# Decode attention tail: PSUM bank layout of the per-sequence output matmuls, their copy into o_lat, and the PE/DVE handshake before the value up-projection

A Trainium2 kernel in raw Bass, reviewed for correctness before it was run.

## The reference

~~~python
import jax, jax.numpy as jnp
from jax import lax
import numpy as np
D_MODEL = 1024
BATCH = 1
SEQ = 1024
DEPTH = 2
DEC_BATCH = 8
DEC_SEQ = 4
PAST_LEN = 4096
PAGE_SIZE = 128
EPS = 1e-6
POOL_GROUPS = 4
POOL_GC = 64
POOL_W = POOL_GROUPS * POOL_GC
POOL_WINDOWS = (2, 4, 8, 16)
POOL_BUF = 15
MLA_H = 8
Q_LORA = 256
KV_LORA = 128
NOPE = 64
ROPE_DIM = 32
V_DIM = 64
MLA_W = MLA_H * V_DIM
ROPE_BASE = 10000.0
MLA_SCALE = (NOPE + ROPE_DIM) ** -0.5
Q_BLOCK = 128
GLA_H = 4
GLA_DK = 32
GLA_DV = 64
GLA_W = GLA_H * GLA_DV
GATE_RANK = 16
GATE_TAU = 16.0
GLA_CHUNK = 64
IN_WIDTHS = (POOL_W, Q_LORA, KV_LORA, ROPE_DIM, GLA_H * GLA_DK, GLA_H * GLA_DK, GLA_W, GATE_RANK, GLA_W)
IN_SPLITS = tuple(int(s) for s in np.cumsum(IN_WIDTHS)[:-1])
P_IN = sum(IN_WIDTHS)
MIX_W = POOL_W + MLA_W + GLA_W
N_MEM = 256
X_H = 4
X_HD = 128
X_W = X_H * X_HD
N_GROUPS = 4
EXP_PER_GROUP = 8
N_EXPERTS = N_GROUPS * EXP_PER_GROUP
TOP_K = 2
D_EXPERT = 256
MOE_BLOCK = 128
kernel_name = 'hybrid_pool_mla_gla_hiermoe_step'
def rmsnorm(x, g):
    xf = x.astype(jnp.float32)
    y = xf * lax.rsqrt(jnp.mean(xf * xf, axis=-1, keepdims=True) + EPS)
    return (y * g.astype(jnp.float32)).astype(x.dtype)
def rope(x, pos):
    half = ROPE_DIM // 2
    inv = ROPE_BASE ** (-jnp.arange(half, dtype=jnp.float32) * 2.0 / ROPE_DIM)
    ang = pos.astype(jnp.float32)[:, None] * inv[None, :]
    shape = (1, ang.shape[0]) + (1,) * (x.ndim - 3) + (half,)
    c = jnp.cos(ang).reshape(shape)
    s = jnp.sin(ang).reshape(shape)
    xf = x.astype(jnp.float32)
    x1, x2 = xf[..., :half], xf[..., half:]
    return jnp.concatenate([x1 * c - x2 * s, x1 * s + x2 * c], axis=-1).astype(x.dtype)
def pool_mixer(u, u_prev, pos0, w_pool, pool_scale):
    B, T, _ = u.shape
    ue = jnp.concatenate([u_prev.astype(u.dtype), u], axis=1).astype(jnp.float32)
    cs = jnp.concatenate([jnp.zeros((B, 1, POOL_W), jnp.float32), jnp.cumsum(ue, axis=1)], axis=1)
    end = cs[:, POOL_BUF + 1:POOL_BUF + 1 + T]
    cnt_pos = pos0 + jnp.arange(T) + 1
    parts = []
    for g, w in enumerate(POOL_WINDOWS):
        ch = slice(g * POOL_GC, (g + 1) * POOL_GC)
        start = cs[:, POOL_BUF + 1 - w:POOL_BUF + 1 - w + T, ch]
        cnt = jnp.minimum(cnt_pos, w).astype(jnp.float32)
        parts.append((end[..., ch] - start) / cnt[None, :, None])
    pooled = jnp.concatenate(parts, axis=-1) - u.astype(jnp.float32)
    mixed = jnp.einsum('btgc,gcd->btgd', pooled.reshape(B, T, POOL_GROUPS, POOL_GC), w_pool.astype(jnp.float32))
    y = (mixed.reshape(B, T, POOL_W) * pool_scale.astype(jnp.float32)).astype(u.dtype)
    return y, ue[:, -POOL_BUF:].astype(u.dtype)
def mla_attend(q_lat, q_pe, kc, kr, q_pos, k_pos):
    B, T, H, C = q_lat.shape
    qb = Q_BLOCK if T % Q_BLOCK == 0 else T
    n = T // qb
    def block(args):
        ql, qp, pq = args
        s = (jnp.einsum('bthc,blc->bhtl', ql, kc) + jnp.einsum('bthr,blr->bhtl', qp, kr)).astype(jnp.float32) * MLA_SCALE
        s = jnp.where(k_pos[None, None, None, :] <= pq[None, None, :, None], s, -jnp.inf)
        p = jax.nn.softmax(s, axis=-1).astype(kc.dtype)
        return jnp.einsum('bhtl,blc->bthc', p, kc)
    def split(a):
        return a.reshape((B, n, qb) + a.shape[2:]).swapaxes(0, 1)
    out = lax.map(block, (split(q_lat), split(q_pe), q_pos.reshape(n, qb)))
    return out.swapaxes(0, 1).reshape(B, T, H, C)
def gla(q, k, v, log_a, s0):
    B, T, H, DK = q.shape
    DV = v.shape[-1]
    C = GLA_CHUNK if T % GLA_CHUNK == 0 else T
    n = T // C
    def chunks(a):
        return a.astype(jnp.float32).reshape(B, n, C, H, a.shape[-1]).transpose(1, 0, 3, 2, 4)
    qc = chunks(q) * (DK ** -0.5)
    kc, vc, gc = chunks(k), chunks(v), chunks(log_a)
    causal = jnp.tril(jnp.ones((C, C), dtype=bool))[None, None, :, :, None]
    def step(S, inp):
        qb, kb, vb, gb = inp
        b = jnp.cumsum(gb, axis=2)
        o_inter = jnp.einsum('bhtk,bhkv->bhtv', qb * jnp.exp(b), S)
        decay = jnp.exp(jnp.where(causal, b[:, :, :, None, :] - b[:, :, None, :, :], -jnp.inf))
        att = jnp.einsum('bhtsk,bhsk->bhts', qb[:, :, :, None, :] * decay, kb)
        o_intra = jnp.einsum('bhts,bhsv->bhtv', att, vb)
        b_last = b[:, :, -1:, :]
        S = jnp.exp(b_last[:, :, 0, :])[..., None] * S + jnp.einsum('bhsk,bhsv->bhkv', kb * jnp.exp(b_last - b), vb)
        return S, o_inter + o_intra
    S, o = lax.scan(step, s0.astype(jnp.float32), (qc, kc, vc, gc))
    return o.transpose(1, 0, 3, 2, 4).reshape(B, T, H, DV), S
def token_mixer(h, pos0, pool_prev, gla_s0, ckv_past, kpe_past, lw):
    B, T, _ = h.shape
    pos = pos0 + jnp.arange(T, dtype=jnp.int32)
    u, cq, ckv, kpe, gq, gk, gv, ga, go = jnp.split(h @ lw['w_in'], IN_SPLITS, axis=-1)
    ya, pool_new = pool_mixer(u, pool_prev, pos0, lw['w_pool'], lw['pool_scale'])
    q = (rmsnorm(cq, lw['g_qn']) @ lw['w_uq']).reshape(B, T, MLA_H, NOPE + ROPE_DIM)
    q_lat = jnp.einsum('bthn,chn->bthc', q[..., :NOPE], lw['w_uk'])
    q_pe = rope(q[..., NOPE:], pos)
    ckv = rmsnorm(ckv, lw['g_kvn'])
    kpe = rope(kpe, pos)
    if ckv_past is None:
        keys_c, keys_r, k_pos = ckv, kpe, pos
    else:
        keys_c = jnp.concatenate([ckv_past, ckv.astype(ckv_past.dtype)], axis=1)
        keys_r = jnp.concatenate([kpe_past, kpe.astype(kpe_past.dtype)], axis=1)
        k_pos = jnp.concatenate([jnp.arange(ckv_past.shape[1], dtype=jnp.int32), pos])
    o_lat = mla_attend(q_lat, q_pe, keys_c, keys_r, pos, k_pos)
    yb = jnp.einsum('bthc,chv->bthv', o_lat, lw['w_uv']).reshape(B, T, MLA_W).astype(h.dtype)
    log_a = jax.nn.log_sigmoid((ga @ lw['w_gk2'] + lw['b_gk']).astype(jnp.float32)) / GATE_TAU
    o, s_new = gla(gq.reshape(B, T, GLA_H, GLA_DK), gk.reshape(B, T, GLA_H, GLA_DK),
                   gv.reshape(B, T, GLA_H, GLA_DV), log_a.reshape(B, T, GLA_H, GLA_DK), gla_s0)
    gate = jax.nn.silu(go.astype(jnp.float32)).reshape(B, T, GLA_H, GLA_DV)
    yc = (rmsnorm(o, lw['g_gla']) * gate).reshape(B, T, GLA_W).astype(h.dtype)
    y = jnp.concatenate([ya, yb, yc], axis=-1) @ lw['w_out']
    return y, pool_new, ckv, kpe, s_new.astype(h.dtype)
def cross_attn(h, mk, mv, w_xq, w_xo):
    B, T, _ = h.shape
    q = (h @ w_xq).reshape(B, T, X_H, X_HD)
    s = jnp.einsum('bthd,bmhd->bhtm', q, mk).astype(jnp.float32) * (X_HD ** -0.5)
    p = jax.nn.softmax(s, axis=-1).astype(mv.dtype)
    o = jnp.einsum('bhtm,bmhd->bthd', p, mv).reshape(B, T, X_W)
    return (o @ w_xo).astype(h.dtype)
def hier_moe(h, w_rg, b_rg, w_re, b_re, w_eg, w_eu, w_ed):
    B, T, D = h.shape
    n = B * T
    x2 = h.reshape(n, D)
    g_logit = (x2 @ w_rg).astype(jnp.float32) + b_rg.astype(jnp.float32)
    g_sel = jnp.argmax(g_logit, axis=-1)
    g_w = jnp.take_along_axis(jax.nn.softmax(g_logit, axis=-1), g_sel[:, None], axis=1)[:, 0]
    e_logit = ((x2 @ w_re).astype(jnp.float32) + b_re.astype(jnp.float32)).reshape(n, N_GROUPS, EXP_PER_GROUP)
    e_logit = jnp.take_along_axis(e_logit, g_sel[:, None, None], axis=1)[:, 0]
    top_p, top_i = lax.top_k(jax.nn.softmax(e_logit, axis=-1), TOP_K)
    gates = g_w[:, None] * top_p / jnp.sum(top_p, axis=-1, keepdims=True)
    expert = (g_sel[:, None] * EXP_PER_GROUP + top_i).reshape(-1).astype(jnp.int32)
    s = n * TOP_K
    order = jnp.argsort(expert)
    e_sorted = expert[order]
    counts = jnp.bincount(expert, length=N_EXPERTS)
    starts = jnp.cumsum(counts) - counts
    pcounts = (counts + MOE_BLOCK - 1) // MOE_BLOCK * MOE_BLOCK
    pends = jnp.cumsum(pcounts)
    pstarts = pends - pcounts
    dest_sorted = (pstarts[e_sorted] + jnp.arange(s) - starts[e_sorted]).astype(jnp.int32)
    dest = jnp.zeros((s,), jnp.int32).at[order].set(dest_sorted)
    n_blocks = -(-s // MOE_BLOCK) + N_EXPERTS
    rows = jnp.zeros((n_blocks * MOE_BLOCK, D), h.dtype).at[dest].set(x2[jnp.arange(s) // TOP_K])
    block_e = jnp.minimum(jnp.searchsorted(pends, jnp.arange(n_blocks) * MOE_BLOCK, side='right'), N_EXPERTS - 1)
    def expert_block(args):
        xb, e = args
        hid = jax.nn.silu(xb @ w_eg[e]) * (xb @ w_eu[e])
        return hid @ w_ed[e]
    out = lax.map(expert_block, (rows.reshape(n_blocks, MOE_BLOCK, D), block_e)).reshape(-1, D)
    y_slot = out[dest].reshape(n, TOP_K, D).astype(jnp.float32)
    y = jnp.einsum('nkd,nk->nd', y_slot, gates)
    return y.astype(h.dtype).reshape(B, T, D)
def layer(x, pos0, pool_prev, gla_s0, ckv_past, kpe_past, mem_k, mem_v, lw):
    y, pool_new, ckv_new, kpe_new, s_new = token_mixer(rmsnorm(x, lw['g_mix']), pos0, pool_prev, gla_s0, ckv_past, kpe_past, lw)
    x = x + y
    x = x + cross_attn(rmsnorm(x, lw['g_x']), mem_k, mem_v, lw['w_xq'], lw['w_xo'])
    x = x + hier_moe(rmsnorm(x, lw['g_ffn']), lw['w_rg'], lw['b_rg'], lw['w_re'], lw['b_re'], lw['w_eg'], lw['w_eu'], lw['w_ed'])
    return x, pool_new, ckv_new, kpe_new, s_new
def setup_inputs(seed: int = 0) -> dict:
    key = jax.random.key(seed)
    ks = iter(jax.random.split(key, 48))
    def nrm(shape, scale=1.0):
        return jax.random.normal(next(ks), shape, jnp.float32) * scale
    def gain(shape):
        return 1.0 + 0.02 * jax.random.normal(next(ks), shape, jnp.float32)
    n_pages = PAST_LEN // PAGE_SIZE
    n_used = DEC_BATCH * n_pages
    n_phys = n_used + n_used // 4
    L = DEPTH
    return {
        'x_prompt': nrm((BATCH, SEQ, D_MODEL)),
        'x_sample': nrm((DEC_BATCH, DEC_SEQ, D_MODEL)),
        'mem_prompt': nrm((BATCH, N_MEM, D_MODEL)),
        'cache_ckv': nrm((L, n_phys, PAGE_SIZE, KV_LORA)),
        'cache_kpe': nrm((L, n_phys, PAGE_SIZE, ROPE_DIM)),
        'page_table': jax.random.permutation(next(ks), n_phys)[:n_used].reshape(DEC_BATCH, n_pages).astype(jnp.int32),
        'state_pool': nrm((L, DEC_BATCH, POOL_BUF, POOL_W), 0.5),
        'state_gla': nrm((L, DEC_BATCH, GLA_H, GLA_DK, GLA_DV), 0.5),
        'cache_mem_k': nrm((L, DEC_BATCH, N_MEM, X_H, X_HD)),
        'cache_mem_v': nrm((L, DEC_BATCH, N_MEM, X_H, X_HD)),
        'g_mix': gain((L, D_MODEL)),
        'w_in': nrm((L, D_MODEL, P_IN), D_MODEL ** -0.5),
        'w_pool': nrm((L, POOL_GROUPS, POOL_GC, POOL_GC), POOL_GC ** -0.5),
        'pool_scale': gain((L, POOL_W)),
        'g_qn': gain((L, Q_LORA)),
        'w_uq': nrm((L, Q_LORA, MLA_H * (NOPE + ROPE_DIM)), Q_LORA ** -0.5),
        'g_kvn': gain((L, KV_LORA)),
        'w_uk': nrm((L, KV_LORA, MLA_H, NOPE), KV_LORA ** -0.5),
        'w_uv': nrm((L, KV_LORA, MLA_H, V_DIM), KV_LORA ** -0.5),
        'w_gk2': nrm((L, GATE_RANK, GLA_H * GLA_DK), GATE_RANK ** -0.5),
        'b_gk': nrm((L, GLA_H * GLA_DK), 0.1),
        'g_gla': gain((L, GLA_DV)),
        'w_out': nrm((L, MIX_W, D_MODEL), MIX_W ** -0.5),
        'g_x': gain((L, D_MODEL)),
        'g_mem': gain((L, D_MODEL)),
        'w_xq': nrm((L, D_MODEL, X_W), D_MODEL ** -0.5),
        'w_xk': nrm((L, D_MODEL, X_W), D_MODEL ** -0.5),
        'w_xv': nrm((L, D_MODEL, X_W), D_MODEL ** -0.5),
        'w_xo': nrm((L, X_W, D_MODEL), X_W ** -0.5),
        'g_ffn': gain((L, D_MODEL)),
        'w_rg': nrm((L, D_MODEL, N_GROUPS), D_MODEL ** -0.5),
        'b_rg': nrm((L, N_GROUPS), 0.01),
        'w_re': nrm((L, D_MODEL, N_EXPERTS), D_MODEL ** -0.5),
        'b_re': nrm((L, N_EXPERTS), 0.01),
        'w_eg': nrm((L, N_EXPERTS, D_MODEL, D_EXPERT), D_MODEL ** -0.5),
        'w_eu': nrm((L, N_EXPERTS, D_MODEL, D_EXPERT), D_MODEL ** -0.5),
        'w_ed': nrm((L, N_EXPERTS, D_EXPERT, D_MODEL), D_EXPERT ** -0.5),
        'g_final': gain((D_MODEL,)),
    }
def reference(x_prompt, x_sample, mem_prompt, cache_ckv, cache_kpe, page_table, state_pool, state_gla,
              cache_mem_k, cache_mem_v, g_mix, w_in, w_pool, pool_scale, g_qn, w_uq, g_kvn, w_uk, w_uv,
              w_gk2, b_gk, g_gla, w_out, g_x, g_mem, w_xq, w_xk, w_xv, w_xo, g_ffn, w_rg, b_rg, w_re, b_re,
              w_eg, w_eu, w_ed, g_final):
    B = x_prompt.shape[0]
    DB = x_sample.shape[0]
    past_len = page_table.shape[1] * cache_ckv.shape[2]
    xp, xs = x_prompt, x_sample
    ckv_p, kpe_p, pool_p, gla_p, mk_p, mv_p = [], [], [], [], [], []
    ckv_s, kpe_s, pool_s, gla_s = [], [], [], []
    for l in range(DEPTH):
        lw = {'g_mix': g_mix[l], 'w_in': w_in[l], 'w_pool': w_pool[l], 'pool_scale': pool_scale[l],
              'g_qn': g_qn[l], 'w_uq': w_uq[l], 'g_kvn': g_kvn[l], 'w_uk': w_uk[l], 'w_uv': w_uv[l],
              'w_gk2': w_gk2[l], 'b_gk': b_gk[l], 'g_gla': g_gla[l], 'w_out': w_out[l],
              'g_x': g_x[l], 'w_xq': w_xq[l], 'w_xo': w_xo[l], 'g_ffn': g_ffn[l],
              'w_rg': w_rg[l], 'b_rg': b_rg[l], 'w_re': w_re[l], 'b_re': b_re[l],
              'w_eg': w_eg[l], 'w_eu': w_eu[l], 'w_ed': w_ed[l]}
        mem_n = rmsnorm(mem_prompt, g_mem[l])
        mk = (mem_n @ w_xk[l]).reshape(B, N_MEM, X_H, X_HD)
        mv = (mem_n @ w_xv[l]).reshape(B, N_MEM, X_H, X_HD)
        pool0 = jnp.zeros((B, POOL_BUF, POOL_W), xp.dtype)
        gla0 = jnp.zeros((B, GLA_H, GLA_DK, GLA_DV), jnp.float32)
        xp, pn, cn, kn, sn = layer(xp, 0, pool0, gla0, None, None, mk, mv, lw)
        ckv_p.append(cn); kpe_p.append(kn); pool_p.append(pn); gla_p.append(sn); mk_p.append(mk); mv_p.append(mv)
        ckv_past = cache_ckv[l][page_table].reshape(DB, past_len, KV_LORA)
        kpe_past = cache_kpe[l][page_table].reshape(DB, past_len, ROPE_DIM)
        xs, pn, cn, kn, sn = layer(xs, past_len, state_pool[l], state_gla[l], ckv_past, kpe_past,
                                   cache_mem_k[l], cache_mem_v[l], lw)
        ckv_s.append(cn); kpe_s.append(kn); pool_s.append(pn); gla_s.append(sn)
    y_prompt = rmsnorm(xp, g_final)
    y_sample = rmsnorm(xs, g_final)
    return (y_prompt, y_sample,
            jnp.stack(ckv_p), jnp.stack(kpe_p), jnp.stack(pool_p), jnp.stack(gla_p), jnp.stack(mk_p), jnp.stack(mv_p),
            jnp.stack(ckv_s), jnp.stack(kpe_s), jnp.stack(pool_s), jnp.stack(gla_s))
_drawn_inputs = setup_inputs
def setup_inputs(seed=0):
    import zlib
    import numpy as np
    out = dict(_drawn_inputs(seed))
    spreads = {}
    factors = {'cache_kpe': 4.471, 'g_qn': 5.203, 'g_x': 4.65, 'g_mem': 2.834, 'g_final': 2.711}
    for name, (base, spread) in spreads.items():
        noise = np.random.default_rng([zlib.crc32(name.encode()), seed]).standard_normal(out[name].shape)
        drawn = base * np.exp(spread * noise) if base else spread * noise
        out[name] = __import__('jax').numpy.asarray(drawn.astype(out[name].dtype))
    for name, factor in factors.items():
        out[name] = (out[name] * factor).astype(out[name].dtype)
    return out
~~~

## The kernel before

This version failed with a data race:

~~~text
PsumBankConflict: PSUM bank conflict (core 0): PE WRITE(ps) and the earlier PE WRITE(ps) both use PSUM bank 4, partitions 0-31, and nothing orders them: the earlier instruction is PE instruction #2050 and engine PE is only synchronized with PE instructions through #2048. PSUM collision: two Tensor Engine matmuls from different row tiles (stationary operands at SBUF partitions 0 and 32, tiling mode 32x128) write the same PSUM bank quadrant (partitions 0-127 and 0-127) without ordering. The PE array runs different row tiles of one tiling mode concurrently; on trn2 this is NRT error 1004 (PSUM_COLLISION) at 4 or more fp32 columns per matmul and silently wrong sums at 1-2 columns. Order the two with a semaphore wait, or put them on different banks. (neuron-cc's scheduler fences such pairs, in a pass concourse does not run; Tile serializes the accesses to each PSUM bank.)
Prior Instruction I-2604 :  PE Matmult out=[dt.float32@ps_set+2048:[[4096, 128], [1, 32]]] in=[dt.float32@arena_set+30336:[[36592, 32], [1, 32]], dt.float32@arena_set+36448:[[36592, 32], [1, 128]]] start_tensor_calc=False stop_tensor_calc=True tile_size=(32, 128) tile_position=(0, 0) 
Current Instruction I-2606 :  PE Matmult out=[dt.float32@ps_set+2080:[[4096, 128], [1, 32]]] in=[dt.float32@arena_set+1201280:[[36592, 32], [1, 32]], dt.float32@arena_set+1207392:[[36592, 32], [1, 128]]] start_tensor_calc=False stop_tensor_calc=True tile_size=(32, 128) tile_position=(32, 0) 
~~~

Parts that the change does not touch are left out, as marked.

~~~python
from contextlib import ExitStack
import numpy as np
import concourse.bass as bass
from concourse import mybir
F32 = mybir.dt.float32
I32 = mybir.dt.int32
U8 = mybir.dt.uint8
ALU = mybir.AluOpType
ACT = mybir.ActivationFunctionType
AX = mybir.AxisListType.X
P = 128
DEPTH, D, SEQ, DB, DT = 2, 1024, 1024, 8, 4
KT = D // P
ND = DB * DT
TOK = SEQ + ND
NCH = 3
CH = TOK // NCH
NT = SEQ // P
EPS = 1e-6
H, NOPE, ROPE, VD = 8, 64, 32, 64
QK = NOPE + ROPE
MLA_SCALE = float(QK) ** -0.5
GH, GK, GV = 4, 32, 64
GW = GH * GV
LEVELS = (64, 32, 16, 8, 4, 2, 1)
POOL_BUF = 15
WINDOWS = (2, 4, 8, 16)
PAGES, PAGE = 32, 128
PAST = PAGES * PAGE
KROW = 32
BLK = PAST // P
XH, XHD, NMEM = 4, 128, 256
X_SCALE = float(XHD) ** -0.5
NG, EPG, NE, DE = 4, 8, 32, 256
CAP = 128
OVER = 16
NBLK = NE + OVER
WE = KT * 2 * DE + DE // P * D
NR = NG + NE
NEG = -1e30
SCRATCH = 6640
DSPLIT = 5
NSLOT = 3
NPHYS = 320
NXQ = (NT + 1) * P
LOG_SCALE = float(np.log(GK ** -0.5))
IN_MT, OUT_MT, XK_MT, XQ_MT, XO_MT = 8, 8, 4, 4, 8
RING = 4
RING_USES = IN_MT + OUT_MT + XK_MT + XQ_MT + XO_MT // 2
# ... lines 50 to 56 left out
NCONST = _at
# ... lines 58 to 63 left out
NVEC = _at
# ... lines 65 to 102 left out
def build(nc, ins, outs):
    with ExitStack() as ctx:
        def sb(name, shape, dt=F32):
            return ctx.enter_context(nc.sbuf_tensor(name, shape, dt))
        sems = []
        def sem(name):
            s = ctx.enter_context(nc.semaphore(name))
# ... lines 110 to 117 left out
        W = KT * TOK
# ... lines 119 to 122 left out
        slots = nc.dram_tensor("slots", [NBLK * CAP, D], F32).ap()
        arena = sb("arena", [P, 3 * W + (NT + 1) * 512 + SCRATCH])
        ps = ctx.enter_context(nc.psum_tensor("ps", [P, 8, 512], F32))
# ... lines 126 to 133 left out
        MIX, XN, PR, VG = 0, W, 2 * W, 3 * W
        SC = 3 * W + (NT + 1) * 512
# ... lines 136 to 178 left out
        NL = len(LEVELS) + 1
# ... lines 180 to 193 left out
        HB = BLK // 2
        ct, k4 = view(XN + NSLOT * 5120, 2, HB, P), view(XN + NSLOT * 5120 + 4096, 2, 512)
        pd, pdt = view(XN + NSLOT * 5120 + 5120, 2 * 512), view(S2, 2, 512)
        o_part, o_lat = view(S2 + 1024, DB, P), view(S2 + 2048, H, DB, DT)
        p_new, w_sel = view(S2 + 2304, DB, ND), view(S2 + 2560, DB, ND)
        ckv_rep, pn_t, pn_w = view(SC + 256, 4, ND), view(SC + 384, 2, ND), view(SC + 448, DB, ND)
# ... lines 200 to 216 left out
        R = SC + 288 + NXQ
# ... lines 218 to 232 left out
        slots_clear = ctx.enter_context(nc.semaphore("slots_clear"))
        next_layer = ctx.enter_context(nc.semaphore("next_layer"))
        setup = ctx.enter_context(nc.semaphore("setup"))
        y_stored = ctx.enter_context(nc.semaphore("y_stored"))
# ... lines 237 to 242 left out
        lin_done, lin_evac = sem("lin_done"), sem("lin_evac")
        act_step, dve_step, pool_step = sem("act_step"), sem("dve_step"), sem("pool_step")
        wvg_full, vg_done, vg_evac = sem("wvg_full"), sem("vg_done"), sem("vg_evac")
        lat_sq, lat_ssq, lat_norm = sem("lat_sq"), sem("lat_ssq"), sem("lat_norm")
# ... lines 247 to 266 left out
        sc_done, m_ready, pd_ready, pv_done, o_kept = sem("sc_done"), sem("m_ready"), sem("pd_ready"), sem("pv_done"), sem("o_kept")
        tail_pe, tail_dve = sem("tail_pe"), sem("tail_dve")
        ck_full = [sem(f"ck_full{j}") for j in range(NSLOT)]
        mem_full, wxv_full, msq_ready, mssq_ready = sem("mem_full"), sem("wxv_full"), sem("msq_ready"), sem("mssq_ready")
# ... lines 271 to 437 left out
        def _(pe):
            pe.wait_ge(setup, 80)
            with pe.Fori(0, DEPTH) as l:
# ... lines 441 to 662 left out
                for k in range(2):
                    mm = pe.transpose(ps[:, 6, k * ND:(k + 1) * ND], g_o[0:ND, 0, k * P:(k + 1) * P], ident[0:ND, 0:ND])
                mm.then_inc(ot_done, 1)
                stage_end(pe, 3)
                pe.wait_ge(tail_dve, 1)
                pe.transpose(ps[:, 3, 0:P], ckv_rep.rearrange("p r k -> p (r k)"), ident).then_inc(tail_pe, 1)
                for n in range(DB):
                    out = ps[0:ND, 7, n * ND:(n + 1) * ND]
                    pe.matmul(out, q_dec[:, n, :], ckv_new, start=True, stop=False)
                    mm = pe.matmul(out, qpe_new[64:96, n, :], kr_new[64:96, :], start=False, stop=True)
                mm.then_inc(tail_pe, 1)
                def ring_turns(u, blocks):
                    if u >= 2:
                        pe.wait_ge(turn_free[u % 2], u // 2)
                    for j, b in enumerate(blocks):
                        mm = pe.transpose(ps[:, u % 2, j * P:(j + 1) * P], b, ident)
                    mm.then_inc(turned, 1)
                def turn_half(n, h, u):
                    s = n % NSLOT
                    for g in range(4):
                        ring_turns(u + g, [ck[s][:, HB * h + 4 * g + j, :] for j in range(4)])
                    if 2 * n + h >= 1:
                        pe.wait_ge(k4_evac, 2 * n + h)
                    for g in range(4):
                        mm = pe.transpose(ps[:, 2, g * P:(g + 1) * P],
                                          kr_c[s][:, HB * h + 4 * g:HB * h + 4 * g + 4, :].rearrange("p j r -> p (j r)"), ident)
                    mm.then_inc(k4_done, 1)
                def turn_probs(n, u):
                    pe.wait_ge(pd_ready, n + 2)
                    for g in range(2):
                        ring_turns(u + g, [pd[:, (4 * g + j) * P:(4 * g + j + 1) * P] for j in range(4)])
                def latent_scores(n, h, first):
                    bank = 4 + 2 * (n % 2) + h
                    for j in range(4):
                        mm = pe.matmul(ps[ND * j:ND * (j + 1), bank, :].rearrange("p (g k) -> p g k", g=4), q_dec[:, n, :],
                                       ct[:, h].rearrange("p (g j) k -> p g j k", j=4)[:, :, j, :],
                                       start=first, stop=not first, skip_group_check=True)
                    return mm
                def rope_scores(n, h, first):
                    return pe.matmul(ps[:, 4 + 2 * (n % 2) + h, :], qpe_dec[:, n, :, :].rearrange("p j q -> p (j q)"), k4[:, h, :],
                                     start=first, stop=not first, skip_group_check=True)
                def half_ready(n, h, u):
                    pe.wait_ge(turn_free[0], (u + 4) // 2)
                    pe.wait_ge(turn_free[1], (u + 4) // 2)
                    pe.wait_ge(k4_evac, 2 * n + h + 1)
                def values(n, u):
                    pe.wait_ge(turn_free[0], (u + 2) // 2)
                    pe.wait_ge(turn_free[1], (u + 2) // 2)
                    if n >= 1:
                        pe.wait_ge(o_kept, n)
                    for g in range(8):
                        for j in range(4):
                            mm = pe.matmul(ps[ND * j:ND * (j + 1), 3, 0:P],
                                           pdt[:, g // 4, (g % 4) * P + ND * j:(g % 4) * P + ND * (j + 1)],
                                           ck[n % NSLOT][:, 4 * g + j, :], start=g == 0, stop=g == 7, skip_group_check=True)
                    mm.then_inc(pv_done, 1)
                u = 0
                for n in range(DB):
                    pe.wait_ge(ck_full[n % NSLOT], 32 * (n // NSLOT + 1))
                    u0 = u
                    turn_half(n, 0, u0)
                    u = u0 + 4
                    if n >= 1:
                        up = u
                        turn_probs(n - 1, up)
                        u += 2
                    u1 = u
                    turn_half(n, 1, u1)
                    u = u1 + 4
                    half_ready(n, 0, u0)
                    rope_scores(n, 0, True)
                    latent_scores(n, 0, False)
                    if n == 1:
                        pe.wait_ge(tail_dve, 3)
                    if n >= 1:
                        values(n - 1, up)
                    half_ready(n, 1, u1)
                    latent_scores(n, 1, True)
                    rope_scores(n, 1, False).then_inc(sc_done, 1)
                pe.wait_ge(pd_ready, DB + 1)
                pe.wait_ge(tail_dve, 4)
                pe.wait_ge(k4_evac, 2 * DB)
                pe.transpose(ps[0:DB, 2, 0:P], m_all, ident)
                pe.transpose(ps[0:DB, 2, P:P + ND], m_new[0:ND, :], ident[0:ND, 0:ND])
                pe.transpose(ps[0:DB, 2, 160:160 + P], l_all, ident)
                pe.transpose(ps[0:DB, 2, 160 + P:320], l_new[0:ND, :], ident[0:ND, 0:ND]).then_inc(tail_pe, 1)
                turn_probs(DB - 1, u)
                values(DB - 1, u)
                pe.wait_ge(tail_dve, 6)
                pe.transpose(ps[:, 2, 0:DB], st_e[0:DB, 0:4, :].rearrange("p j q -> p (j q)"), ident[0:DB, 0:DB])
                pe.transpose(ps[0:ND, 2, DB:2 * DB], st_e[0:DB, 4, :], ident[0:DB, 0:DB]).then_inc(tail_pe, 1)
                pe.wait_ge(tail_dve, 7)
                for g in range(2):
                    mm = pe.transpose(ps[:, 2, 64 + g * ND:64 + (g + 1) * ND], pn_w[0:ND, 4 * g:4 * g + 4, :].rearrange("p b k -> p (b k)"),
                                      ident[0:ND, 0:ND])
                mm.then_inc(tail_pe, 1)
                pe.wait_ge(tail_dve, 8)
                pe.wait_ge(o_kept, DB)
                for n in range(DB):
                    r = slice(ND * (n % 4), ND * (n % 4) + ND)
                    out = ps[:, 4, n * ND:(n + 1) * ND]
                    pe.matmul(out, o_part[:, n, :], w_sel[:, n, :], start=True, stop=False)
                    mm = pe.matmul(out, ckv_tok[r, :], pn_t[r, n // 4, :], start=False, stop=True)
                mm.then_inc(tail_pe, 1)
                pe.wait_ge(tail_dve, 9)
                for h in range(H):
                    mm = pe.matmul(ps[64 * (h % 2):64 * (h % 2) + 64, 5, (h // 2) * ND:(h // 2 + 1) * ND],
                                   wuv[:, h * VD:(h + 1) * VD], o_lat[:, h].rearrange("p b t -> p (b t)"),
                                   start=True, stop=True, skip_group_check=True)
                mm.then_inc(tail_pe, 1)
                stage_end(pe, 4)
                linear(1, IN_MT, 2, mix)
                pe.wait_ge(msq_ready, 1)
                for k in range(KT):
                    mm = pe.matmul(ps[:, 6, 0:NMEM], ones, mem_sq[:, k, :], start=k == 0, stop=k == KT - 1)
                mm.then_inc(mssq_ready, 1)
                linear(1, IN_MT + RING, 3, mix)
                stage_end(pe, 5)
                pe.wait_ge(sq_ready, NCH + KT)
                sum_squares(lambda k, c: sq[:, k, chunks[c][1]], None, KT, NCH, 0, sq_ready, ssq_ready)
                pe.wait_ge(mnorm_ready, 1)
                pe.wait_ge(wxv_full, 16)
                for t in range(2):
                    for k in range(KT):
                        mm = pe.matmul(ps[:, 6 + t, :], mem_n[:, k, t * P:(t + 1) * P], wxv[:, k, :], start=k == 0, stop=k == KT - 1)
                    mm.then_inc(mv_done, 1)
                pe.wait_ge(std_ready, 2 * NCH)
                for j in range(XK_MT):
                    pe.wait_ge(ring_full[j], 16 * 5)
                    pe.wait_ge(lin_evac, IN_MT + OUT_MT + j + 1)
                    for k in range(KT):
                        mm = pe.matmul(ps[:, (j % 2) * NCH, 0:NMEM], ring[:, j, k, :], mem_n[:, k, :], start=k == 0, stop=k == KT - 1)
                    mm.then_inc(lin_done, 1)
                linear(1, IN_MT + OUT_MT + XK_MT, 5, xn, normed=NCH)
                stage_end(pe, 6)
                def x_scores(n, p):
                    pe.wait_ge(qt_ready, n + 1)
                    for h in range(XH):
                        mm = pe.matmul(ps[:, 2 * p + h // 2, (h % 2) * NMEM:(h % 2 + 1) * NMEM], qt[:, p, h, :], mk[:, h, :],
                                       start=True, stop=True)
                    mm.then_inc(xs_done, 1)
                def x_turn(n, p):
                    pe.wait_ge(xp_ready, n + 1)
                    for g in range(2):
                        pe.wait_ge(xt_evac, 2 * n + g)
                        for h in range(XH):
                            mm = pe.transpose(ps[:, 4 + g, h * P:(h + 1) * P], px[:, p, h, g * P:(g + 1) * P], ident)
                        mm.then_inc(xt_done, 1)
                def x_values(n, p):
                    pe.wait_ge(xt_evac, 2 * n + 2)
                    pe.wait_ge(xon_ready, n)
                    for h in range(XH):
                        for g in range(2):
                            mm = pe.matmul(ps[:, 6, h * P:(h + 1) * P], pxt[:, p, g, h * P:(h + 1) * P], mv[:, g, h * P:(h + 1) * P],
                                           start=g == 0, stop=g == 1)
                    mm.then_inc(xv_done, 1)
                def x_back(n, p, w):
                    pe.wait_ge(xon_ready, n + 1)
                    pe.wait_ge(xot_evac, n)
                    for h in range(XH):
                        mm = pe.transpose(ps[:, 7, h * w:(h + 1) * w], xon[0:w, p, h, :], ident[0:w, 0:w])
                    mm.then_inc(xot_done, 1)
                def x_tile(n, p, before=True, ahead=True):
                    x_turn(n, p)
                    if ahead:
                        x_scores(n + 2, p)
                    if before:
                        x_back(n - 1, 1 - p, P)
                    x_values(n, p)
                x_scores(0, 0)
                x_scores(1, 1)
                x_tile(0, 0, before=False)
                x_tile(1, 1)
                with pe.Fori(0, (NT - 4) // 2) as i:
                    for p in range(2):
                        x_tile(2 * i + p + 2, p)
                x_tile(NT - 2, 0, ahead=False)
                x_turn(NT - 1, 1)
                pe.wait_ge(qt_ready, NT + 1)
                for b in range(DB):
                    pe.wait_ge(kd_full[b % 2], 16 * (b // 2 + 1))
                    for h in range(XH):
                        mm = pe.matmul(ps[0:ND, h // 2, (h % 2) * NMEM:(h % 2 + 1) * NMEM], d_qm[:, h, b, :], kd[:, b % 2, h, :],
                                       start=b == 0 and h % 2 == 0, stop=b == DB - 1, skip_group_check=True)
                    mm.then_inc(kd_used if b < DB - 1 else xs_done, 1)
                x_back(NT - 2, 0, P)
                x_values(NT - 1, 1)
                x_back(NT - 1, 1, P)
                pe.wait_ge(xp_ready, NT + 1)
                pe.wait_ge(xt_evac, 2 * NT)
                for g in range(2):
                    for h in range(XH):
                        mm = pe.transpose(ps[:, 4, (g * XH + h) * ND:(g * XH + h + 1) * ND], px[0:ND, 0, h, g * P:(g + 1) * P],
                                          ident[0:ND, 0:ND])
                mm.then_inc(dt_done, 1)
                pe.wait_ge(dpt_ready, 1)
                for b in range(DB):
                    pe.wait_ge(vd_full[b % 2], 16 * (b // 2 + 1))
                    for g in range(2):
                        for h in range(XH):
                            mm = pe.matmul(ps[0:ND, 6, h * P:(h + 1) * P], d_pt[:, g * XH + h, b, :], vd[:, b % 2, g, h * P:(h + 1) * P],
                                           start=b + g + h == 0, stop=b == DB - 1 and g == 1, skip_group_check=True)
                    mm.then_inc(vd_used if b < DB - 1 else xv_done, 1)
                x_back(NT, 0, ND)
                stage_end(pe, 7)
                linear(1, IN_MT + OUT_MT + XK_MT + XQ_MT, 6, co, units=4, per=2)
# ... lines 869 to 964 left out
        def _(act):
            step = Steps(act, act_step)
            act.wait_ge(setup, 80)
            with act.Fori(0, DEPTH) as l:
# ... lines 969 to 1126 left out
                def probs(n):
                    act.wait_ge(m_ready, n + 1)
                    act.activation(pd, ps[:, 4 + 2 * (n % 2):6 + 2 * (n % 2), :].rearrange("p a n -> p (a n)"), ACT.Exp,
                                   bias=m_neg[:, n:n + 1], scale=MLA_SCALE, accum_out=l_all[:, n:n + 1]).then_inc(pd_ready, 1)
                act.wait_ge(tail_dve, 3)
                act.activation(p_new[0:ND], p_new[0:ND], ACT.Exp, scale=MLA_SCALE).then_inc(pd_ready, 1)
                u = 0
# ... lines 1134 to 1146 left out
                take_turn(u, pdt[:, 0, :])
                act.wait_ge(tail_dve, 5)
                act.activation(st_e[0:DB], st_d[0:DB], ACT.Exp, scale=MLA_SCALE).then_inc(pd_ready, 1)
                act.wait_ge(tail_pe, 7)
# ... lines 1151 to 1273 left out
        def _(dve):
            step = Steps(dve, dve_step)
            dve.wait_ge(setup, 80)
            step(dve.tensor_copy(lmask[:, :, :], lmask_f))
            step.restart()
            with dve.Fori(0, DEPTH) as l:
# ... lines 1280 to 1298 left out
                E = POOL_BUF + DT
# ... lines 1300 to 1499 left out
                                                 op0=ALU.mult, op1=ALU.add).then_inc(st_ready, 1)
                        norm_o(n + 1, p, P, vg[:, bass.ds(n, 1), GW:512].rearrange("p a v -> p (a v)"))
                        step.sync()
                        step.restart()
                dve.wait_ge(g_pool, NT + 1 + 1)
                dve.wait_ge(st_ready, NT + 1)
                step(dve.tensor_copy(g_b[:, 0, 0:ND], la[:, SEQ:TOK]))
                b4 = g_b[:, 0, 0:ND].rearrange("p (b t) -> p b t", b=DB)
                for t in range(1, DT):
                    step(dve.tensor_tensor(b4[:, :, t:t + 1], b4[:, :, t:t + 1], b4[:, :, t - 1:t], ALU.add))
                step.mark(dve.tensor_tensor(g_ek[0][:, 0:ND].rearrange("p (b t) -> p b t", b=DB),
                                            b4[:, :, DT - 1:DT].broadcast_to([P, DB, DT]), b4, ALU.subtract))
                decays(0, ND, range(NL - 3, NL - 1)).then_inc(g_sub, 1)
                dve.wait_ge(g_exp, NT + 2)
                dve.wait_ge(at_done, NL * NT + 1)
                for lv in (NL - 3, NL - 2, NL - 1):
                    step.mark(dve.tensor_tensor(g_k[0][:, lv, 0:ND], g_e[:, 0, lv, 0:ND], pr[:, 7, SEQ:TOK], ALU.mult))
                step.mark(dve.tensor_tensor(g_kt[:, 0, 0:ND], g_ek[0][:, 0:ND], pr[:, 7, SEQ:TOK], ALU.mult))
                step(dve.tensor_tensor(g_qe[:, 0, 0:ND], pr[:, 6, SEQ:TOK], g_eb[0][:, 0:ND], ALU.mult))
                step.mark(dve.tensor_tensor(d_qe, g_qe[:, 0, 0:ND].unsqueeze(1).broadcast_to([P, DB, ND]),
                                            con("colbatch").rearrange("p (b t) -> p b t", b=DB), ALU.mult))
                step(dve.tensor_tensor(g_q0[:, 0, :, 0:ND], pr[:, 6, SEQ:TOK].unsqueeze(1).broadcast_to([P, GH, ND]),
                                       hm.broadcast_to([P, GH, ND]), ALU.mult))
                queries(0, ND, range(NL - 3, NL - 1))
                take_levels(NL * NT, 0, ND, [NL - 1, NL - 3, NL - 2])
                dve.wait_ge(kt_evac, NT + 1)
                dve.tensor_tensor(d_kt[0:ND], g_ktt[0:ND, 0, :].unsqueeze(1).broadcast_to([ND, DB, P]),
                                  con("rowbatch", ND).unsqueeze(2).broadcast_to([ND, DB, P]), ALU.mult).then_inc(dkt_ready, 1)
                norm_o(NT + 1, 0, ND, vg[0:ND, NT, GW:512])
                for b in range(DB):
                    dve.wait_ge(st_done, NT + b + 1)
                    dve.wait_ge(st_ready, NT + b + 1)
                    step(dve.tensor_tensor(g_tmp, ps[:, 7 - 2 * (b % 2), 0:GW], bd, ALU.mult))
                    dve.scalar_tensor_tensor(out=d_state[:, b, :], in0=d_state[:, b, :], scalar=g_last[:, 0, b:b + 1], in1=g_tmp,
                                             op0=ALU.mult, op1=ALU.add).then_inc(st_ready, 1)
                step.sync()
                step.restart()
                stage_end(dve, 3)
                dve.tensor_copy(ckv_rep, ckv_new.unsqueeze(1).broadcast_to([P, 4, ND])).then_inc(tail_dve, 1)
                dve.wait_ge(tail_pe, 1)
                dve.tensor_copy(ckv_tok, ps[:, 3, 0:P]).then_inc(tail_dve, 1)
                dve.wait_ge(tail_pe, 2)
                step(dve.tensor_tensor(p_new[0:ND], ps[0:ND, 7, 0:DB * ND].rearrange("p (b k) -> p b k", b=DB),
                                       con("newmask", ND).rearrange("p (b k) -> p b k", b=DB), ALU.add))
                step(dve.tensor_reduce(m_new[0:ND, :], p_new[0:ND], AX, ALU.max))
                dve.tensor_tensor(p_new[0:ND], p_new[0:ND], m_new[0:ND, :].unsqueeze(2).broadcast_to([ND, DB, ND]),
                                  ALU.subtract).then_inc(tail_dve, 1)
                def take_turn(u, dst):
                    dve.wait_ge(turned, u + 1)
                    dve.tensor_copy(dst, ps[:, 1, :]).then_inc(turn_free[1], 1)
                def maxima(n):
                    dve.wait_ge(sc_done, n + 1)
                    step(dve.reduce_max(m_all[:, n:n + 1], ps[:, 4 + 2 * (n % 2):6 + 2 * (n % 2), :].rearrange("p a n -> p (a n)"), AX))
                    dve.tensor_scalar(m_neg[:, n:n + 1], m_all[:, n:n + 1], -MLA_SCALE, None, ALU.mult).then_inc(m_ready, 1)
                def keep_o(n):
                    dve.wait_ge(pv_done, n + 1)
                    dve.tensor_copy(o_part[:, n, :], ps[:, 3, 0:P]).then_inc(o_kept, 1)
                u = 0
                for n in range(DB):
                    if n >= 1:
                        maxima(n - 1)
                    for h in range(2):
                        take_turn(u + 1, ct[:, h, 4:8, :].rearrange("p b k -> p (b k)"))
                        take_turn(u + 3, ct[:, h, 12:16, :].rearrange("p b k -> p (b k)"))
                        u += 4
                        if h == 0:
                            dve.wait_ge(k4_done, 2 * n + 1)
                            dve.tensor_copy(k4[:, 0, :], ps[:, 2, :]).then_inc(k4_evac, 1)
                            if n >= 1:
                                take_turn(u + 1, pdt[:, 1, :])
                                u += 2
                    if n >= 1:
                        keep_o(n - 1)
                dve.wait_ge(pd_ready, 1)
                step.mark(dve.tensor_reduce(l_new[0:ND, :], p_new[0:ND], AX, ALU.add))
                maxima(DB - 1)
                step.sync()
                dve.sem_inc(tail_dve, 1)
                dve.wait_ge(tail_pe, 3)
                step(dve.tensor_copy(st_t[0:DB].rearrange("p a j q -> p (a j q)"), ps[0:DB, 2, 0:320]))
                step(dve.tensor_reduce(st_m[0:DB, :], st_t[0:DB, 0].rearrange("p j q -> p q j"), AX, ALU.max))
                dve.tensor_tensor(st_d[0:DB], st_t[0:DB, 0], st_m[0:DB, :].unsqueeze(1).broadcast_to([DB, 5, ND]),
                                  ALU.subtract).then_inc(tail_dve, 1)
                take_turn(u + 1, pdt[:, 1, :])
                dve.wait_ge(pd_ready, DB + 2)
                step(dve.tensor_tensor(st_d[0:DB], st_e[0:DB], st_t[0:DB, 1], ALU.mult))
                step(dve.tensor_reduce(st_r[0:DB, :], st_d[0:DB].rearrange("p j q -> p q j"), AX, ALU.add))
                step(dve.reciprocal(st_r[0:DB, :], st_r[0:DB, :]))
                dve.tensor_tensor(st_e[0:DB], st_e[0:DB], st_r[0:DB, :].unsqueeze(1).broadcast_to([DB, 5, ND]),
                                  ALU.mult).then_inc(tail_dve, 1)
                keep_o(DB - 1)
                dve.wait_ge(tail_pe, 4)
                step.mark(dve.tensor_tensor(w_sel, con("sel").unsqueeze(1).broadcast_to([P, DB, ND]),
                                            ps[:, 2, 0:DB].unsqueeze(2).broadcast_to([P, DB, ND]), ALU.mult))
                dve.tensor_tensor(pn_w[0:ND], p_new[0:ND], ps[0:ND, 2, DB:2 * DB].unsqueeze(2).broadcast_to([ND, DB, ND]),
                                  ALU.mult).then_inc(tail_dve, 1)
                dve.wait_ge(tail_pe, 5)
                step.sync()
                dve.tensor_copy(pn_t, ps[:, 2, 64:64 + 2 * ND].rearrange("p (g q) -> p g q", g=2)).then_inc(tail_dve, 1)
                dve.wait_ge(tail_pe, 6)
                dve.tensor_copy(o_lat, ps[:, 4, 0:DB * ND].rearrange("p (b h t) -> p h b t", b=DB, h=H)).then_inc(tail_dve, 1)
                dve.wait_ge(tail_dve, 9)
                step.sync()
                step.restart()
                stage_end(dve, 4)
                def add_linear(tiles, first, at=0):
                    for j in range(tiles):
                        dve.wait_ge(lin_done, first + j + 1)
                        xs = x[:, at + j, :].rearrange("p (c n) -> p c n", c=NCH)
                        dve.tensor_tensor(xs, xs, ps[:, (j % 2) * NCH:(j % 2 + 1) * NCH, 0:CH], ALU.add).then_inc(lin_evac, 1)
                add_linear(RING, IN_MT)
                dve.wait_ge(mstd_ready, 1)
                step(dve.reciprocal(mem_r, mem_r))
                for k in range(KT):
                    last = dve.scalar_tensor_tensor(out=mem_n[:, k, :], in0=mem[:, k, :], scalar=gain("g_mem", k), in1=mem_r,
                                                    op0=ALU.mult, op1=ALU.mult)
                last.then_inc(mnorm_ready, 1)
                add_linear(RING, IN_MT + RING, RING)
                stage_end(dve, 5)
                norm(NCH, KT, x, xn, "g_x", rstd[:, 0, :], CH, NCH, std_ready, norm_ready)
                dve.wait_ge(lin_evac, IN_MT + OUT_MT + XK_MT + 2)
                for j in range(XQ_MT):
                    dve.wait_ge(lin_done, IN_MT + OUT_MT + XK_MT + j + 1)
                    dve.tensor_copy(xq[:, j, 0:TOK].rearrange("p (c n) -> p c n", c=NCH),
                                    ps[:, (j % 2) * NCH:(j % 2 + 1) * NCH, 0:CH]).then_inc(lin_evac, 1)
                step.restart()
                stage_end(dve, 6)
                def x_max(n, p, w):
                    dve.wait_ge(xs_done, n)
                    step(dve.tensor_reduce(xm[0:w, p, 0:4], ps[0:w, 2 * p:2 * p + 2, :].rearrange("p a (h m) -> p (a h) m", h=2),
                                           AX, ALU.max))
                    dve.tensor_scalar(xm[0:w, p, 4:8], xm[0:w, p, 0:4], -X_SCALE, None, ALU.mult).then_inc(xm_ready, 1)
                def x_recip(n, p, w):
                    dve.wait_ge(xp_ready, n)
                    step.mark(dve.reciprocal(xm[0:w, p, 12:16], xm[0:w, p, 8:12]))
                def x_norm(n, p, w):
                    dve.wait_ge(xv_done, n)
                    step.sync()
                    dve.tensor_tensor(xon[0:w, p], ps[0:w, 6, :].rearrange("p (h v) -> p h v", h=XH),
                                      xm[0:w, p, 12:16].unsqueeze(2).broadcast_to([w, XH, XHD]), ALU.mult).then_inc(xon_ready, 1)
                def x_keep(n, w, dst):
                    dve.wait_ge(xot_done, n)
                    dve.tensor_copy(dst, ps[:, 7, 0:XH * w].rearrange("p (h t) -> p h t", h=XH)).then_inc(xot_evac, 1)
                def x_tile(n, p, before=True, ahead=True):
                    x_recip(n, p, P)
                    if ahead:
                        step.sync()
                        x_max(n + 2, p, P)
                    x_norm(n, p, P)
                    if before:
                        x_keep(n - 1, P, co[:, :, bass.ds(P * (n - 2), P)])
                    step.restart()
                x_max(1, 0, P)
                x_max(2, 1, P)
                x_tile(1, 0, before=False)
                x_tile(2, 1)
                with dve.Fori(0, (NT - 4) // 2) as i:
                    for p in range(2):
                        x_tile(2 * i + p + 3, p)
                x_tile(NT - 1, 0, ahead=False)
                x_recip(NT, 1, P)
                x_max(NT + 1, 0, ND)
                x_keep(NT - 1, P, co[:, :, SEQ - 2 * P:SEQ - P])
                x_norm(NT, 1, P)
                x_keep(NT, P, co[:, :, SEQ - P:SEQ])
                x_recip(NT + 1, 0, ND)
                for c in range(2 * XH):
                    if c == 0:
                        dve.wait_ge(dt_done, 1)
                    last = dve.tensor_tensor(d_pt[:, c], ps[:, 4, c * ND:(c + 1) * ND].unsqueeze(1).broadcast_to([P, DB, ND]),
                                             con("colbatch").rearrange("p (b t) -> p b t", b=DB), ALU.mult)
                last.then_inc(dpt_ready, 1)
                x_norm(NT + 1, 0, ND)
                x_keep(NT + 1, ND, co[:, :, SEQ:TOK])
                step.restart()
                stage_end(dve, 7)
                add_linear(KT, IN_MT + OUT_MT + XK_MT + XQ_MT)
                stage_end(dve, 8)
                dve.memset(lgt[0:NR, TOK:NXQ], 0.0).then_inc(lg_evac, 1)
                norm(2 * NCH, KT, x, xn, "g_ffn", rstd[:, 0, :], CH, NCH, std_ready, norm_ready)
                dve.wait_ge(lt_done, 1)
                step(dve.tensor_copy(lg, ps[:, 3, 0:(NT + 1) * NR].rearrange("p (t e) -> p t e", e=NR)))
                def wide(a, n):
                    return a.unsqueeze(2).broadcast_to([P, NT + 1, n])
                def every(a):
                    return a.unsqueeze(1).broadcast_to([P, NT + 1, a.shape[1]])
                def first_of_max(v, n, m, onehot):
                    step(dve.tensor_reduce(m, v, AX, ALU.max))
                    step(dve.tensor_tensor(onehot, v, wide(m, n), ALU.is_equal))
                    tmp = r_tmp[:, :, 0:n]
                    step(dve.tensor_tensor(tmp, onehot, every(con("iota32")[:, 0:n]), ALU.mult))
                    step(dve.tensor_reduce(r_min, tmp, AX, ALU.min))
                    step(dve.tensor_tensor(onehot, tmp, wide(r_min, n), ALU.is_equal))
                first_of_max(lg[:, :, 0:NG], NG, gm, g_oh)
                step(dve.tensor_tensor(r_exp[:, :, 0:NG], lg[:, :, 0:NG], wide(gm, NG), ALU.subtract))
                step(dve.tensor_scalar(g_oh, g_oh, 1.0, -NEG, ALU.subtract, ALU.mult))
                for g in range(NG):
                    step.mark(dve.tensor_tensor(e_all[:, :, g * EPG:(g + 1) * EPG], lg[:, :, NG + g * EPG:NG + (g + 1) * EPG],
                                                g_oh[:, :, g:g + 1].broadcast_to([P, NT + 1, EPG]), ALU.add))
                step.sync()
                first_of_max(e_all, NE, m1, oh1)
# ... lines 1701 to 1915 left out
_INS = ("x", "ring", "wvg", "wpool", "wgk", "wuv", "w_h", "vec", "consts", "rope", "lmask", "pool_prev", "pool_old", "state_gla", "pages", "cache_ckv", "cache_kpe", "mem", "wxv", "mem_k", "mem_v", "w_r", "w_e")
_OUTS = (("y", (P, KT, TOK)), ("ckv", (DEPTH, P, TOK)), ("kpe", (DEPTH, ROPE, TOK)), ("pool_p", (DEPTH, POOL_BUF, GW)),
         ("pool_s", (DEPTH, DB, POOL_BUF, GW)), ("gla_p", (DEPTH, GH, GK, GV)), ("gla_s", (DEPTH, DB, GH, GK, GV)),
         ("mk", (DEPTH, P, XH, NMEM)), ("mv", (DEPTH, P, 2, XH * XHD)))
def layout(i):
    L = DEPTH
# ... lines 1922 to 1975 left out
def kernel(**inputs):
# ... lines 1977 to 1980 left out
    for name, a in layout(inputs).items():
        arrays["in_" + name] = a
        ins[name] = nc.dram_tensor("in_" + name, a.shape, mybir.dt.from_np(a.dtype), kind="ExternalInput").ap()
    for name, shape in _OUTS:
        outs[name] = nc.dram_tensor("out_" + name, shape, F32, kind="ExternalOutput").ap()
# ... lines 1986 to 1998 left out
~~~

## The change

The eight per-sequence matmul pairs of the decode tail used to write one PSUM bank from four different row tiles, which the checker rejected. This version spreads them over banks 4 to 7 by `n % 4`, so each bank sees only one row tile from their 32-row matmuls. DVE then gathers the result into `o_lat` with two copies instead of one. PE waits for both copies before it reuses bank 5 for the `wuv` product.

~~~diff
--- before.py
+++ after.py
@@ -759,13 +759,14 @@
                 pe.wait_ge(tail_dve, 8)
                 pe.wait_ge(o_kept, DB)
                 for n in range(DB):
                     r = slice(ND * (n % 4), ND * (n % 4) + ND)
-                    out = ps[:, 4, n * ND:(n + 1) * ND]
+                    out = ps[:, 4 + n % 4, (n // 4) * ND:(n // 4 + 1) * ND]
                     pe.matmul(out, o_part[:, n, :], w_sel[:, n, :], start=True, stop=False)
                     mm = pe.matmul(out, ckv_tok[r, :], pn_t[r, n // 4, :], start=False, stop=True)
                 mm.then_inc(tail_pe, 1)
                 pe.wait_ge(tail_dve, 9)
+                pe.wait_ge(dve_step, 8)
                 for h in range(H):
                     mm = pe.matmul(ps[64 * (h % 2):64 * (h % 2) + 64, 5, (h // 2) * ND:(h // 2 + 1) * ND],
                                    wuv[:, h * VD:(h + 1) * VD], o_lat[:, h].rearrange("p b t -> p (b t)"),
                                    start=True, stop=True, skip_group_check=True)
@@ -1596,9 +1597,10 @@
                 dve.wait_ge(tail_pe, 5)
                 step.sync()
                 dve.tensor_copy(pn_t, ps[:, 2, 64:64 + 2 * ND].rearrange("p (g q) -> p g q", g=2)).then_inc(tail_dve, 1)
                 dve.wait_ge(tail_pe, 6)
-                dve.tensor_copy(o_lat, ps[:, 4, 0:DB * ND].rearrange("p (b h t) -> p h b t", b=DB, h=H)).then_inc(tail_dve, 1)
+                step.mark(dve.tensor_copy(o_lat[:, :, 0:4, :], ps[:, 4:8, 0:ND].rearrange("p b (h t) -> p h b t", h=H)))
+                dve.tensor_copy(o_lat[:, :, 4:8, :], ps[:, 4:8, ND:2 * ND].rearrange("p b (h t) -> p h b t", h=H)).then_inc(tail_dve, 1)
                 dve.wait_ge(tail_dve, 9)
                 step.sync()
                 step.restart()
                 stage_end(dve, 4)
~~~

## The check

The check is the build for the chip, then a run in the instruction-level simulator with its race detector on. The run must end, and the outputs must be finite and agree with the reference within bounds. The ways it can end:

A. it passes
B. a data race: two accesses to the same memory (SBUF, PSUM or DRAM) that nothing orders, a PSUM bank conflict among them
C. a semaphore race: a wait that different increments can meet, or an increment or clear that is not ordered with a wait and can change what the wait sees
D. deadlock or hang: instructions wait on each other for ever, whether the build finds the cycle, the simulator stops, or the run times out
E. NaN or inf turns up in an output or on the way
F. wrong values: finite, but they differ from the reference by more than the check allows
G. a read of memory that was never written or still holds another tile's data, or an access out of bounds
H. the build refuses the kernel: no space, an operand or instruction that the hardware rules do not allow, or a check of the builder such as low-precision accumulation
I. the chip stops the program with an error

## The review, before the run

**Row-tile conflict.** The new target is `ps[:, 4 + n % 4, (n // 4) * ND:...]`, and the 32-row operand starts at partition `ND * (n % 4)`.
- Bank 4 takes n=0,4 from row 0, bank 5 takes n=1,5 from row 32, bank 6 takes n=2,6 from row 64, and bank 7 takes n=3,7 from row 96. Each bank has one row tile, so the reported pair is gone.
- The full-height `o_part` matmuls share these banks. The earlier run accepted that mix: it complained about #2050 against the next 32-row matmul, not about the full-height one between them.
- The Trainium skill's PSUM page says a starting matmul clears written-bits over the bank and not data. The n=4 start therefore cannot harm the finished n=0 group.

**Earlier users of banks 4–7.** The last scores (n=6 in banks 4,5 and n=7 in banks 6,7) are read by `maxima` on DVE and `probs` on ACT. `pe.wait_ge(pd_ready, DB + 1)` counts one increment for `p_new` and eight for `probs`, so all nine are in. `maxima(7)` precedes `probs(7)` through `m_ready`. The new-key scores in bank 7 were consumed before `tail_dve` 3. Safe.

**Layout.** Copy one reads columns 0:32 of banks 4–7 (n=0..3) into `o_lat[:, :, 0:4, :]`. Copy two reads columns 32:64 (n=4..7) into `4:8`. Both sides are [128, 8, 4, 4] with the same `(h t)` order as before. Values, dtypes and bounds hold.

**Bank 5 reuse.** Both copies read bank 5, and `wuv` then writes it. The second copy raises `tail_dve` to 9, and PE waits for 9. The checker speaks of synchronisation "through #2048", a prefix of an engine's stream. The accepted run already relied on that: `w_sel` reads bank 2 with only a `step.mark`, and PE rewrites bank 2 after the next DVE instruction's `tail_dve` 7. The first copy is therefore covered by `tail_dve` 9 alone.

**`tail_pe` and `tail_dve` counts.** `tail_pe` reaches 6 at the output matmuls and 7 at `wuv`. `tail_dve` still receives a single increment from the pair of copies, so 9 is right.

**The added `pe.wait_ge(dve_step, 8)`.** This place deserves the least trust. `dve_step` was DVE's private step counter, and `step.restart()` takes it back to the start. The `Steps` class is not shown, but its use inside `Fori` bodies with fixed wait values requires a real reset.

The increments since the restart before `stage_end(dve, 3)` are:
- `p_new` and `m_new`: 2.
- Seven `maxima` in the loop: 9.
- `l_new`: 10.
- `maxima(7)`: 11.
- `st_t`, `st_m`, `st_d`, `st_r` and the reciprocal: 16.
- `w_sel`: 17.
- The first `o_lat` copy: 18.

A wait for 8 is met as early as `maxima(5)`, so it says nothing about the copy it was added for.

It also opens a new hazard. After the second copy, DVE runs `dve.wait_ge(tail_dve, 9)`, `step.sync()`, `step.restart()`. PE runs `pe.wait_ge(tail_dve, 9)` and then `pe.wait_ge(dve_step, 8)`. Both engines are released by the same increment, and nothing tells DVE that PE has passed its second wait. The reset comes before `stage_end(dve, 4)`, so the stage barrier does not order them either.

If the reset lands first, PE sees 0 and waits for 8. DVE presumably sits at the stage barrier, so the kernel would hang. If PE gets there first the run continues, but a checker that orders clears against waits should report it. Every other visible wait on `dve_step` belongs to DVE through `Steps`, which is why the local restart was sound before.

The fix is to drop the wait, or to `step.sync()` on DVE before the second copy and rely on `tail_dve` 9.

**Remaining risk.** The previous run stopped in this stage, so that run says nothing about the later stages. The clear-against-wait ordering would be met before any of them.

Chances: A 12%, B 13%, C 58%, D 8%, E 1%, F 4%, G 1%, H 2%, I 1%.

Forecast: C

## The result

The version failed with a semaphore race.

~~~text
SemaphoreRace: DVE (I-6552) clears semaphore 121:dve_step from 18 to 0 and is not ordered after PE (I-2621)'s wait for it >= 8, which this update can make false again: on hardware the wait may pass before that, after it, or never.
~~~

## The repair

A later version passed the same check. Against the failing version:

~~~diff
--- before.py
+++ after.py
@@ -758,20 +758,19 @@
                 mm.then_inc(tail_pe, 1)
                 pe.wait_ge(tail_dve, 8)
                 pe.wait_ge(o_kept, DB)
                 for n in range(DB):
                     r = slice(ND * (n % 4), ND * (n % 4) + ND)
                     out = ps[:, 4 + n % 4, (n // 4) * ND:(n // 4 + 1) * ND]
                     pe.matmul(out, o_part[:, n, :], w_sel[:, n, :], start=True, stop=False)
                     mm = pe.matmul(out, ckv_tok[r, :], pn_t[r, n // 4, :], start=False, stop=True)
                 mm.then_inc(tail_pe, 1)
-                pe.wait_ge(tail_dve, 9)
-                pe.wait_ge(dve_step, 8)
+                pe.wait_ge(tail_dve, 10)
                 for h in range(H):
                     mm = pe.matmul(ps[64 * (h % 2):64 * (h % 2) + 64, 5, (h // 2) * ND:(h // 2 + 1) * ND],
                                    wuv[:, h * VD:(h + 1) * VD], o_lat[:, h].rearrange("p b t -> p (b t)"),
                                    start=True, stop=True, skip_group_check=True)
                 mm.then_inc(tail_pe, 1)
                 stage_end(pe, 4)
                 linear(1, IN_MT, 2, mix)
                 pe.wait_ge(msq_ready, 1)
                 for k in range(KT):
@@ -1592,21 +1591,21 @@
                 dve.wait_ge(tail_pe, 4)
                 step.mark(dve.tensor_tensor(w_sel, con("sel").unsqueeze(1).broadcast_to([P, DB, ND]),
                                             ps[:, 2, 0:DB].unsqueeze(2).broadcast_to([P, DB, ND]), ALU.mult))
                 dve.tensor_tensor(pn_w[0:ND], p_new[0:ND], ps[0:ND, 2, DB:2 * DB].unsqueeze(2).broadcast_to([ND, DB, ND]),
                                   ALU.mult).then_inc(tail_dve, 1)
                 dve.wait_ge(tail_pe, 5)
                 step.sync()
                 dve.tensor_copy(pn_t, ps[:, 2, 64:64 + 2 * ND].rearrange("p (g q) -> p g q", g=2)).then_inc(tail_dve, 1)
                 dve.wait_ge(tail_pe, 6)
-                step.mark(dve.tensor_copy(o_lat[:, :, 0:4, :], ps[:, 4:8, 0:ND].rearrange("p b (h t) -> p h b t", h=H)))
+                dve.tensor_copy(o_lat[:, :, 0:4, :], ps[:, 4:8, 0:ND].rearrange("p b (h t) -> p h b t", h=H)).then_inc(tail_dve, 1)
                 dve.tensor_copy(o_lat[:, :, 4:8, :], ps[:, 4:8, ND:2 * ND].rearrange("p b (h t) -> p h b t", h=H)).then_inc(tail_dve, 1)
-                dve.wait_ge(tail_dve, 9)
+                dve.wait_ge(tail_dve, 10)
                 step.sync()
                 step.restart()
                 stage_end(dve, 4)
                 def add_linear(tiles, first, at=0):
                     for j in range(tiles):
                         dve.wait_ge(lin_done, first + j + 1)
                         xs = x[:, at + j, :].rearrange("p (c n) -> p c n", c=NCH)
                         dve.tensor_tensor(xs, xs, ps[:, (j % 2) * NCH:(j % 2 + 1) * NCH, 0:CH], ALU.add).then_inc(lin_evac, 1)
                 add_linear(RING, IN_MT)
~~~

## Which parts matter

Each of these was run through the same check:

- only the part of the repair at lines 767 to 768 (from `pe.wait_ge(tail_dve, 9)`) of the failing version: deadlocked ("DeadlockException: Deadlock detected! / simulate(): machine quiescent with 38 timeline(s) still parked — deadlock: /   core 0 I-255: parked on SemWait { wait: SyncWait { sync_type: semaphore, id: 105, ant_name: Some("stage_done"), wait_mode: sem_ge_imm, wait_value: Some(16), wait_reg: None }, receive_overhead_ns: 0 }")
- only the part of the repair at lines 1601 to 1603 (from `step.mark(dve.tensor_copy(o_lat[:, :, 0:4, :], ps[:, 4:8, 0:ND].rearra`) of the failing version: failed with a data race ("RaceCondition: Single-core race (core 0) / READ(arena) without proper synchronization with prior op WRITE(arena) which is DVE instruction #777, but this READ is only synchronized with DVE instructions through #776. / Prior Instruction I-6549 : DVE TensorCopy out=[dt.float32@arena_set+35088:[[36592, 128], [32, 8], [1, 16]]] in=[dt.float32@ps_set+2080:[[4096, 128], [4, 8], [512, 4], [1, 4]]]  update:S[tail_dve]++1")

## Why

**The fault.** The change makes PE wait on DVE's private step counter: `pe.wait_ge(dve_step, 8)`. DVE clears that counter in the same stretch of code, at `step.restart()` just before `stage_end(dve, 4)`. Nothing makes DVE wait until PE has passed its wait.

**Order of events.** The second `o_lat` copy raises `tail_dve` to 9. That one increment releases both engines.
- PE passes `pe.wait_ge(tail_dve, 9)` and goes on to `pe.wait_ge(dve_step, 8)`.
- DVE passes `dve.wait_ge(tail_dve, 9)`, runs `step.sync()` and then `step.restart()`.

PE signals nothing to DVE between its two waits, and the clear stands before the stage end. The clear may therefore land before or after PE reads the counter. The tool reports exactly this: DVE "clears semaphore 121:dve_step from 18 to 0 and is not ordered after PE (I-2621)'s wait for it >= 8".

**The arithmetic.** Counting from the restart before `stage_end(dve, 3)`:
- `p_new` and `m_new`: 2.
- Seven `maxima` in the loop: 9.
- `l_new`: 10.
- The last `maxima`: 11.
- `st_t`, `st_m`, `st_d`, and the reduce and reciprocal into `st_r`: 16.
- `w_sel`: 17.
- The marked first copy: 18, the value in the message.

The value 8 is reached in the `maxima` calls, long before the copy. The added wait therefore gave no order for the copy it followed, and it put a second engine on a counter that DVE resets.

**The repair.** PE now waits only for `tail_dve` 10, which `step.restart()` does not clear, and its wait on `dve_step` is gone. Both copies add one to `tail_dve`, and DVE's own wait becomes 10. This is a cure: the unordered wait no longer exists, and PE counts the completion of both copies.

The runs of parts show that the two halves of the repair depend on each other.
- **PE half alone: deadlock.** The visible increments of `tail_dve` are `ckv_rep`, `ckv_tok`, `p_new`, `sem_inc`, `st_d`, `st_e`, `pn_w`, `pn_t` and the second copy, nine in all. PE stands at its wait for 10, before the `wuv` matmuls and `stage_end(pe, 4)`. DVE's ninth increment is behind it, and its next step is `stage_end(dve, 4)`. ACT's `act.wait_ge(tail_pe, 7)` needs the increment after those matmuls. The message shows I-255 parked on `stage_done` for 16 but does not name its engine.
- **DVE half alone: data race.** The first copy now raises `tail_dve` to 9, so PE's unchanged wait is met one copy early. The unordered write reads `ps` at offset 2080, which is bank 4, column 32, so it is the second copy. PE still had `pe.wait_ge(dve_step, 8)` in that run, which shows that this wait does not order the second copy.

The PE lines remove the reported fault. The DVE lines are needed because PE's new count is 10. The bank spreading, `4 + n % 4`, is unchanged between the failing and the passing version.

**Not settled.** Deleting only `pe.wait_ge(dve_step, 8)`, and keeping 9 with the marked first copy, was not run. It would show whether the second copy's increment alone covers the first. The message does not say whether PE's wait had already passed when the clear came. The body of `Steps` and the reset of `tail_dve` are left out.

## On a chip

It can do harm on a chip: if the clear lands before PE reads the counter, PE waits for 8 on a zeroed counter and can hang, while in the other order the run goes on. This rests on the tool's own words, "the wait may pass before that, after it, or never", and on the code, which gives no order; the Trainium skill's architecture overview says that engines run independently and synchronise only through semaphores. How often the bad order would occur is not shown.

## The review in hindsight

The review named the fault and chose the right letter. The deciding step was to ask who resets the counter: "Both engines are released by the same increment, and nothing tells DVE that PE has passed its second wait." Its count of 18 at the clear is the number in the tool's message, and its finding that 8 is met as early as `maxima(5)` explains why the wait was useless as well as unsafe.

One claim was not tested by a run of its own. "The first copy is therefore covered by `tail_dve` 9 alone" was argued from the wording "through #2048" and from the `w_sel` precedent. No run tests it, and the accepted repair gives the first copy its own increment. The proposed fix "drop the wait" is likewise not run.

## What to carry to other kernels

Before one engine waits on a semaphore, find who clears it and what orders the clear after that wait; an engine's private step counter that is reset in place is not safe for another engine to watch while nothing orders the reset after that engine's wait. Count the increments since the last reset: a threshold met by earlier work proves nothing about the instruction it was added for. When one instruction is split in two, check that the waits cover both halves; if an increment is added, raise every wait that counts it, on each engine, in the same change. Here, changing only one side led to a deadlock or to a data race.
